# A change to a kernel

A Trainium2 kernel in Tile. Each change is traced through the code before it is run; then its result is given, and at the end why.

## The inputs

From the reference program:

~~~python
D_MODEL = 1024
BATCH = 1
SEQ = 512
DEPTH = 1
HEAD_DIM = 128
HEADS_PER_GROUP = 4
DILATION_GROUPS = ((128, 1), (512, 4), (2048, 16))
N_GROUPS = 3
ATT_WIDTH = HEADS_PER_GROUP * HEAD_DIM
QKV_WIDTH = N_GROUPS * ATT_WIDTH
BAND_BLOCK = 128
LRU_WIDTH = D_MODEL
LRU_BLOCKS = 16
LRU_BLOCK_DIM = LRU_WIDTH // LRU_BLOCKS
CONV_WIDTH = 4
LRU_C = 8.0
N_BRANCHES = 2
NORM_EPS = 1e-6
NEG_INF = -1e30
SPLIT_SIZES = (QKV_WIDTH, QKV_WIDTH, QKV_WIDTH, ATT_WIDTH, LRU_WIDTH, LRU_WIDTH, N_BRANCHES * D_MODEL)
IN_WIDTH = 3 * QKV_WIDTH + ATT_WIDTH + 2 * LRU_WIDTH + N_BRANCHES * D_MODEL
DEPTH_2 = 2
HEAD_DIM_2 = 64
GM_GROUPS = 4
GM_CHUNK = 128
GM_WIDTH = GM_GROUPS * HEAD_DIM_2
DA_HEADS = 4
DA_QK_DIM = HEAD_DIM_2 // 2
DA_V_DIM = HEAD_DIM_2
DA_QK_WIDTH = DA_HEADS * 2 * DA_QK_DIM
DA_WIDTH = DA_HEADS * DA_V_DIM
NSA_HEADS = 8
NSA_KV_GROUPS = 2
NSA_WIDTH = NSA_HEADS * HEAD_DIM_2
NSA_KV_WIDTH = NSA_KV_GROUPS * HEAD_DIM_2
CMP_LEN = 32
CMP_STRIDE = 16
SLC_LEN = 64
def setup_inputs(seed=0):
    out = dict(first_inputs(seed))
    for name, value in second_inputs(seed + 1).items():
        if name != "x":
            out[name + "_2"] = value
    return out
def setup_inputs(seed=0):
    import zlib
    import numpy as np
    out = dict(_drawn_inputs(seed))
    spreads = {}
    factors = {'b_mod': 4.075,
     'g_pre': 3.17,
     'conv_b': 6.705,
     'b_rg': 64.0,
     'b_ig': 52.069,
     'g_post': 3.913,
     'gm_ln_g_2': 8.0,
     'gm_b_s_2': 2.962,
     'da_lambda_2': 8.0,
     'da_sub_g_2': 6.299,
     'nsa_cmp_pe_2': 48.731}
    for name, (base, spread) in spreads.items():
        noise = np.random.default_rng([zlib.crc32(name.encode()), seed]).standard_normal(out[name].shape)
        drawn = base * np.exp(spread * noise) if base else spread * noise
        out[name] = __import__('jax').numpy.asarray(drawn.astype(out[name].dtype))
    for name, factor in factors.items():
        out[name] = (out[name] * factor).astype(out[name].dtype)
    return out
~~~

## The kernel

This version passes the check below. Parts that the changes do not touch are left out, as marked.

~~~python
import math
import numpy as np
import concourse.bass as bass
import concourse.tile as tile
from concourse import mybir
F32 = mybir.dt.float32
F32R = mybir.dt.float32r
AF = mybir.ActivationFunctionType
ALU = mybir.AluOpType
AX = mybir.AxisListType.X
S = 512
D = 1024
NT = 4
KD = 8
# ... lines 15 to 24 left out
NPC = _o
# ... lines 26 to 78 left out
class TagPool:
    def __init__(self, pool, bufs):
        self.pool, self.bufs = pool, bufs
    def tile(self, shape, dt, name, tag):
        return self.pool.tile(shape, dt, name=name, tag=tag, bufs=self.bufs[tag])
# ... lines 84 to 115 left out
        st, r = P.t(2), P.t(2)
        nc.vector.tensor_scalar(st, self.bc[hf][:, 0:2], 1.0 / D, EPS, op0=ALU.mult, op1=ALU.add)
        nc.gpsimd.tensor_tensor(r, st, P.mhalf.to_broadcast([128, 2]), op=ALU.pow)
# ... lines 119 to 124 left out
class NormMod(Norm):
    def __init__(self, P, xs, a, b):
# ... lines 127 to 129 left out
        self.keep, self.raw = False, []
    def step(self, c, hf):
        P, nc = self.P, self.P.nc
        hs = slice(hf * 256, (hf + 1) * 256)
        if hf == 0:
            self.hh.append(P.s(F32R))
            self.hl.append(P.s(F32R))
            if self.keep:
                self.raw.append(P.s())
        t = self.raw[c][:, hs] if self.keep else P.q()
        hi, lo = self.hh[c][:, hs], self.hl[c][:, hs]
# ... lines 141 to 152 left out
class Forms:
# ... lines 154 to 160 left out
    def sums(self):
# ... lines 162 to 166 left out
        self.t2, self.t3, self.t4 = ([[], []] for _ in range(3))
        four = [None, None]
        for k in range(4):
            t1, t2 = h.raw[k], h.raw[k + 4]
            b2 = b[:, k + 4:k + 5]
            x23 = [P.s(F32R) for _ in range(2)]
            if k % 2 == 0:
                four = [P.s(F32R) for _ in range(2)]
# ... lines 175 to 191 left out
    def over(self):
        P, h = self.P, self.h
        self.t1 = [[t[:, self.r] for t in a[0:4]] for a in (h.hh, h.hl)]
        for k in range(4):
            P.split(h.raw[k][:, self.l], self.t1[0][k], self.t1[1][k])
# ... lines 197 to 219 left out
        P, nc = self.P, self.P.nc
        hs = slice(hf * 256, (hf + 1) * 256)
        if hf == 0:
            t = P.q()
            nc.vector.scalar_tensor_tensor(t, self.xs[c][:, hs], P.col("final_g", c), self.bc[hf], op0=ALU.mult,
                                           op1=ALU.mult)
            nc.sync.dma_start(P.out[c * 128:(c + 1) * 128, hs], t)
            return
        t = self.scaled[c // 2]
        if c > 5:
            nc.vector.tensor_mul(t[:, c % 2], t[:, c % 2], self.bc[hf])
            nc.sync.dma_start(P.out[c * 128:(c + 1) * 128, hs], t[:, c % 2])
        elif c % 2:
            nc.vector.tensor_tensor(t, t, self.bc[hf][:, None, :].to_broadcast([128, 2, 256]), op=ALU.mult)
            nc.sync.dma_start(P.out[(c - 1) * 128:(c + 1) * 128, hs].rearrange("(a p) n -> p a n", a=2), t)
class Prog:
    def __init__(self, tc, A, out):
        self.tc, self.nc, self.A, self.out = tc, tc.nc, A, out
# ... lines 238 to 243 stand in the diff
        self.uid += 1
        return f"{p}{self.uid}"
    def s(self, dt=F32, shape=(128, 512)):
        return self.sp.tile(list(shape), dt, name=self.nm("s"), tag="s")
    def sm(self, shape=(128, 1280), dt=F32):
        return self.sp.tile(list(shape), dt, name=self.nm("sm"), tag="sm")
    def pT(self, shape=(128, 1280), dt=F32):
        return self.sp.tile(list(shape), dt, name=self.nm("pT"), tag="pT")
    def q(self, dt=F32, shape=(128, 256)):
        return self.sp.tile(list(shape), dt, name=self.nm("q"), tag="q")
    def t(self, n=8):
        return self.tp.tile([128, n], F32, name=self.nm("t"), tag="t")
    def acc(self):
        return self.pa.tile([128, 512], F32, name=self.nm("acc"), tag="acc")
    def att(self):
        return self.pt.tile([128, 512], F32, name=self.nm("att"), tag="att")
    def col(self, name, i=0, n=1):
        o = PC[name] + i
        return self.pc[:, o:o + n]
    def k(self, name, n, o=0):
        return self.cc[:, CC[name] + o:CC[name] + o + n]
    def evac(self, out, ps):
        self.flip ^= 1
        if self.flip:
# ... lines 268 to 284 stand in the diff
    def catch_up(self):
        for _ in range(3):
            if self.later:
                self.later.pop(0)()
    def pipeline(self, units, offs, dense=(), every=1, start=0, pin=()):
        dense = list(dense)
        for step in range(len(units) + max(offs)):
            if dense and step >= start and step % every == 0:
                f = dense.pop(0)
                if f:
                    f()
            for st, off in enumerate(offs):
                k = step - off
                if 0 <= k < len(units):
                    if step in pin:
                        with self.tc.issue_after(self.last_mm):
                            units[k][st]()
                    else:
                        units[k][st]()
        for f in dense:
            if f:
                f()
    def wload(self, pieces, kc, w):
        raw = self.wp.tile([128, kc, w], F32, name=self.nm("raw"), tag="raw")
        for c, ap in pieces:
            wd = ap.shape[1]
            self.nc.sync.dma_start(raw[:, :, c:c + wd], ap.rearrange("(k p) n -> p k n", p=128))
        return raw
# ... lines 313 to 322 left out
    def wsplit(self, src, shape):
        hi = self.wp.tile(shape, F32R, name=self.nm("hi"), tag="hi")
        lo = self.wp.tile(shape, F32R, name=self.nm("lo"), tag="lo")
# ... lines 326 to 331 left out
    def mm3(self, ps, hi, lo, xh, xl, kc):
        mm = self.nc.tensor.matmul
        for k in range(kc):
            mm(ps, hi[:, k, :], xh[k], start=(k == 0), stop=False)
        for k in range(kc):
            mm(ps, lo[:, k, :], xh[k], start=False, stop=False)
        for k in range(kc):
            self.last_mm = mm(ps, hi[:, k, :], xl[k], start=False, stop=(k == kc - 1)).ins
    def stepsF(self, pieces, w, kc, xh, xl, cb, view=None, att=()):
        st = {}
        def load():
            st["raw"] = self.wload(pieces, kc, w)
        def step(m):
            if not st:
                load()
            raw = st["raw"]
            src = raw[:, :, m * 128:(m + 1) * 128] if view is None else view(raw, m)
            hi, lo = self.wsplit(src, [128, kc, 128])
            ps = self.att() if m in att else self.acc()
# ... lines 351 to 357 stand in the diff
    def linF(self, *args, **kw):
        for f in self.stepsF(*args, **kw):
            f()
    def stepsT(self, pieces, w, xh, xl, cb, att=()):
        mm = self.nc.tensor.matmul
        st = {}
        def load():
            st["raw"] = self.wload(pieces, KD, w)
        def step(tb):
            if not st:
                load()
            if tb == 0:
                raw = st["raw"]
                st["ws"] = [self.wsplit(raw[:, 4 * a:4 * a + 4, :], [128, 4, w]) for a in range(2)]
            ws = st["ws"]
            ps = (self.att() if tb in [0] else self.acc())[:, 0:w]
            ts = slice(tb * 128, (tb + 1) * 128)
            for i, (x, part) in enumerate(((xh, 0), (xh, 1), (xl, 0))):
                for k in range(KD):
                    self.last_mm = mm(ps, x[k][:, ts], ws[k // 4][part][:, k % 4, :], start=(i == 0 and k == 0),
# ... lines 378 to 384 stand in the diff
    def linT(self, *args):
        for f in self.stepsT(*args):
            f()
    def head_loads(self, i):
        l, s = divmod(i, 3)
        if s == 1:
            w = self.A["w_in_2"][l]
            aps = w[:, 512:768], w[:, 768:1024]
        else:
            aps = self.A["ffn_w_gate_2"][l, s // 2][:, 0:256], self.A["ffn_w_up_2"][l, s // 2][:, 0:256]
        return [lambda ap=ap: self.wload([(0, ap)], KD, 256) for ap in aps]
    def head_prep(self, loads, alloc=None):
        self.pre = {}
        raws = {}
        def one(n):
            if n < 2:
                raws[n] = loads[n]()
            src = raws[n % 2][:, :, (n // 2) * 128:(n // 2 + 1) * 128]
# ... lines 403 to 405 left out
            else:
                parts = []
                for get in alloc[2 * n:2 * n + 2]:
                    w = 4 if get == self.s else KD
                    parts.append([get(shape=(128, w, 128), dt=F32R) for _ in range(KD // w)])
# ... lines 411 to 436 left out
    def head(self, cbs, xh, xl):
        self.head_half(1, xh, xl)
        for cb, (_, _, ps) in zip(cbs, self.done):
# ... lines 440 to 443 left out
    def tail(self, loads, xh, xl, upd, norm, steps=False, prep=None, wide={}, fill={}, early=0):
# ... lines 445 to 447 left out
        def operands(c, hf):
# ... lines 449 to 452 left out
            else:
                while len(ws) <= c // 2:
# ... lines 455 to 481 left out
        nxt = getattr(norm, "nxt", None)
# ... lines 483 to 531 left out
        if steps:
# ... lines 533 to 535 left out
    def mod_tasks(self, w_ap, cs, bias, dst):
        nc = self.nc
        st = {}
        def piece(k):
            def load(k):
                st[k] = self.ap_.tile([128, 1024], F32, name=self.nm("mraw"), tag="mraw")
                nc.sync.dma_start(st[k], w_ap[k * 128:(k + 1) * 128, :])
            def f():
                if k not in st:
                    load(k)
                if k == 0:
                    st["acc"] = self.ap_.tile([128, 1024], F32, name=self.nm("macc"), tag="macc")
                with self.tc.issue_after(self.last_mm):
                    if k == 0:
                        nc.vector.tensor_scalar(st["acc"], st[k], cs[:, 0:1], None, op0=ALU.mult)
                    else:
                        nc.vector.scalar_tensor_tensor(st["acc"], st[k], cs[:, k:k + 1], st["acc"],
                                                       op0=ALU.mult, op1=ALU.add)
            def ahead():
                if k not in st:
                    load(k)
            f.load = ahead
            return f
        def fin():
            acc = st["acc"]
            t = self.ap_.tile([128, 1024], F32, name=self.nm("mraw"), tag="mraw")
# ... lines 562 to 571 left out
    def half_tasks(self, l, i):
# ... lines 573 to 575 left out
        for h in range(2):
            st = {}
            def load(k, h=h, st=st):
                st[k] = self.s()
                o = i * D + h * 512
                nc.sync.dma_start(st[k], w[k * 128:(k + 1) * 128, o:o + 512])
            def piece(k, st=st, load=load):
                for n in range(k, min(k + 3, KD)):
                    if n not in st:
                        load(n)
# ... lines 586 to 588 left out
                        nc.vector.tensor_scalar(st["acc"], st[k], cs[:, 0:1], None, op0=ALU.mult)
                    else:
                        nc.vector.scalar_tensor_tensor(st["acc"], st[k], cs[:, k:k + 1], st["acc"], op0=ALU.mult,
                                                       op1=ALU.add)
# ... lines 593 to 596 left out
                        nc.tensor.matmul(ps[:, c:c + 1], st["acc"][:, c * 128:(c + 1) * 128], self.ones[:, 0:1],
                                         start=(c == 0), stop=(c == 3))
                nc.vector.tensor_tensor(dst[:, h * 4:h * 4 + 4], ps[:, 0:4], self.col("b_ada", l * 72 + i * 8 + h * 4, 4),
                                        op=ALU.add)
            out.append([lambda k=k, f=piece: f(k) for k in range(KD)] + [fin])
        return out
    def modcol(self, i):
        return self.mod[:, i * 8:(i + 1) * 8]
    def ada_tasks(self, l):
        out = []
        w = self.A["w_ada_2"][l]
        for i in range(9):
            out += self.mod_tasks(w[:, i * D:(i + 1) * D], self.cs[:, 8:16],
                                  self.col("b_ada", l * 72 + i * 8, 8), self.modcol(3 + 9 * l + i))
        return out
    def run(self):
        tc = self.tc
        with tc.tile_pool(name="cst", bufs=1) as self.cp, \
             tc.tile_pool(name="wts", bufs=1) as wp, \
             tc.tile_pool(name="ada", bufs=1) as ap_, \
             tc.tile_pool(name="tiny", bufs=24) as self.tp, \
             tc.tile_pool(name="work", bufs=1) as sp, \
# ... lines 619 to 627 stand in the diff
            for l in range(2):
                self.layer(l)
    def setup(self):
        nc, A, cp = self.nc, self.A, self.cp
        self.pc = cp.tile([128, NPC], F32, name="pc")
        nc.sync.dma_start(self.pc, A["pcol"])
        self.x = [cp.tile([128, 512], F32, name=f"x{c}") for c in range(KD)]
        for c in range(KD):
            nc.sync.dma_start(self.x[c], A["xT"][c * 128:(c + 1) * 128, :])
        self.cc = cp.tile([128, NCC], F32, name="cc")
        nc.sync.dma_start(self.cc[:, 0:128], A["cc"][:, 0:128])
        self.ident = self.k("ident", 128)
        self.ones = cp.tile([128, 128], F32, name="ones")
        nc.vector.memset(self.ones, 1.0)
        self.mhalf = cp.tile([128, 1], F32, name="mhalf")
        nc.vector.memset(self.mhalf, -0.5)
        self.euler = cp.tile([128, 1], F32, name="euler")
        nc.vector.memset(self.euler, math.e)
        self.cs = cp.tile([128, 16], F32, name="cs")
        t = self.t(16)
        nc.scalar.activation(t, self.col("c", 0, 16), AF.Tanh, scale=0.5)
        nc.vector.tensor_scalar(t, t, 1.0, 0.5, op0=ALU.add, op1=ALU.mult)
        nc.vector.tensor_mul(self.cs, t, self.col("c", 0, 16))
        self.mod = cp.tile([128, 21 * 8], F32, name="mod")
        self.der = cp.tile([128, 32], F32, name="der")
# ... lines 653 to 659 stand in the diff
        tot = {}
        for c in range(KD):
            eng = nc.gpsimd if c in (1, 4) else nc.vector
            sq = self.s()
            nc.scalar.activation(sq, self.x[c], AF.Square)
            if eng in tot:
                eng.tensor_tensor(tot[eng], tot[eng], sq, op=ALU.add)
            else:
                tot[eng] = sq
        ps = self.att()
        tot, part = tot[nc.vector], tot[nc.gpsimd]
        nc.vector.tensor_add(tot, tot, part)
        for b in range(NT):
            mm(ps[:, b:b + 1], tot[:, b * 128:(b + 1) * 128], self.ones[:, 0:1], start=True, stop=True)
        bc = self.att()
        for _ in range(1):
            mm(bc, self.ones, self.x[0], start=True, stop=True)
        r = self.t(4)
# ... lines 678 to 690 left out
        W = A["w_in"][0][:, 0:3072].rearrange("r (t g c) -> r t g c", t=2, g=3)[:, :, :, 0:128]
        raws, parts, cols, st, sums = [], [], {}, {}, {}
        done = [self.acc() if n < 2 else self.att() for n in range(6)]
        def weights(c):
            if c % 2 == 0:
                raws.append(self.wp.tile([128, 2, 2, 3, 128], F32, name=self.nm("raw"), tag="raw"))
                pair = [self.wp.tile([128, 2, 2, 2, 128], F32R, name=self.nm(n), tag=n) for n in ("hi", "lo")]
# ... lines 698 to 714 left out
        def modulation(c):
            acc = [None, None]
            apart = []
            for a in range(2):
                raw = (self.sm, self.pT)[(c * 2 + a) % 2]((128, 4, 2, 128))
                for j in range(2):
                    nc.sync.dma_start(raw[:, :, j, :], w[a * 512:(a + 1) * 512, j * D + c * 128:j * D + c * 128 + 128]
                                      .rearrange("(k p) n -> p k n", p=128))
                for k in range(4):
                    src = raw[:, k].rearrange("p j n -> p (j n)")
# ... lines 725 to 759 left out
        for c in range(KD + 1):
            if c < KD:
# ... lines 762 to 774 left out
                if c == 0:
                    with self.tc.issue_after(self.last_mm):
                        for _ in range(2):
# ... lines 778 to 786 left out
    def block1(self):
        nc, A = self.nc, self.A
        W = A["w_in"][0]
# ... lines 790 to 799 left out
        vt = {}
        oa = []
        sga = {}
        def proj_v(pair):
            for g in range(3):
                vt[g] = [self.s() for _ in range(2)]
                def cb(tb, ps, g=g):
                    nc.scalar.activation(vt[g][tb // 2][:, (tb % 2) * 256:(tb % 2) * 256 + 256], ps, AF.Copy)
# ... lines 808 to 810 left out
        def proj_qk(j):
            qk, steps = [], []
# ... lines 813 to 815 left out
            for g in range(3):
                r = []
                steps += self.stepsF(qk_pieces(j, g), 256, KD, hh, hl, lambda m, ps, r=r: cb(m, ps, r))
                qk.append(r)
            return qk, steps
# ... lines 821 to 825 left out
        def proj_ga(pair):
            self.linF([(0, W[:, 4608 + pair * 256:4608 + pair * 256 + 256])], 256, KD, hh, hl,
                      lambda m, ps: sga.update({pair * 2 + m: tsilu(ps)}))
        yh, yl = [], []
        def recurrent(p, att=(1,)):
            us, sg = [], []
            steps = self.stepsF([(0, W[:, 5120 + p * 256:5120 + p * 256 + 256])], 256, KD, hh, hl,
                                lambda m, ps: us.append(self.conv(p * 2 + m, ps)), att=att)
            steps += self.stepsF([(0, W[:, 6144 + p * 256:6144 + p * 256 + 256])], 256, KD, hh, hl,
                                 lambda m, ps: sg.append(tsilu(ps)), att=att)
            def scan():
                self.fg += self.lru(p, us, sg, yh, yl)
            return steps + [scan]
        def gate(store):
            def cb(m, ps):
                t = self.s()
                nc.scalar.activation(t, ps, AF.Tanh, scale=0.5)
                store[m] = t
            return cb
        tg = {}
        def proj_gate(p):
            tg[p] = {}
            return self.stepsF([(0, W[:, 7168 + p * 256:7168 + p * 256 + 256])], 256, KD, hh, hl, gate(tg[p]), att=(1,))
        qk = [[self.s(), self.s()] for _ in range(3)]
        for n in range(6):
            put(qk[n % 3][n // 3])(self.done[n])
        proj_v(0)
        proj_ga(0)
        for j in range(4):
            if j < 3:
                nqk, steps = proj_qk(j + 1)
            else:
# ... lines 858 to 864 stand in the diff
                self.lru_params()
            qk = nqk
        again(0, 3)
        def halved(src, hi, lo):
            nc.scalar.activation(hi, src, AF.Copy, scale=0.5)
            nc.vector.scalar_tensor_tensor(lo, src, 0.5, hi.bitcast(F32), op0=ALU.mult, op1=ALU.subtract)
        oh, ol = [], []
        for j in range(4):
            if j < 3:
                o2 = (self.sm if j < 2 else self.pT)((128, 2, 512), F32R)
                hi, lo = o2[:, 0, :], o2[:, 1, :]
            else:
                hi, lo = self.s(F32R), self.s(F32R)
            halved(oa[j], hi, lo)
            oh.append(hi)
            ol.append(lo)
        mh, ml = [], []
        for p in range(4):
            if p:
                for f in proj_gate(p):
                    f()
            ts = tg[p]
            def cb(m, ps, p=p, ts=ts):
                nc.vector.scalar_tensor_tensor(ts[m], ts[m], 1.0, ps, op0=ALU.add, op1=ALU.mult)
                nc.sync.dma_start(self.spill[p * 2 + m], ts[m])
            self.linF([(0, A["w_pa"][0][:, p * 256:p * 256 + 256])], 256, 4, oh, ol, cb, att=(1,))
# ... lines 891 to 897 stand in the diff
                      lambda m, ps: gate(tb)(p * 2 + m, ps), att=(1,))
        while self.fg:
            self.fg.pop(0)()
        again(3, 7)
        for p in range(4):
            def cb(m, ps):
                c = p * 2 + m
                m1 = self.s()
                nc.sync.dma_start(m1, self.spill[c])
                nc.vector.scalar_tensor_tensor(tb[c], tb[c], 1.0, ps, op0=ALU.add, op1=ALU.mult)
                nc.vector.tensor_add(m1, m1, tb[c])
                hi, lo = self.s(F32R), self.s(F32R)
                halved(m1, hi, lo)
                mh.append(hi)
                ml.append(lo)
            self.linF([(0, A["w_pb"][0][:, p * 256:p * 256 + 256])], 256, KD, yh, yl, cb, att=(1,))
        wo = A["w_o"][0]
        outs = []
# ... lines 916 to 919 left out
        prep = self.head_prep(self.head_loads(0), [self.sm] * 3 + [self.pT] * 2 + [self.s] * 3)
        wide = {}
        def widen(p, alloc):
            raw = self.wload([(0, wo[:, p * 256:p * 256 + 256])], KD, 256)
            for m in range(2):
                src = raw[:, :, m * 128:(m + 1) * 128]
                if alloc is None:
                    hi, lo = ([t[:, k, :] for k in range(KD)] for t in self.wsplit(src, [128, KD, 128]))
                else:
                    parts = [[self.s(F32R, (128, 4, 128)) for _ in range(2)] for _ in range(2)]
                    for a in range(2):
                        self.split(src[:, a * 4:a * 4 + 4, :], parts[0][a], parts[1][a])
                    hi, lo = ([t[k // 4][:, k % 4, :] for k in range(KD)] for t in parts)
                wide[p * 2 + m] = (hi, lo, mh, ml)
        ws = [None] * 2
        def narrow(p):
            ws[p] = self.wsplit(self.wload([(0, wo[512:1024, p * 256:p * 256 + 256])], 4, 256), [128, 4, 256])
        narrow(0)
        narrow(1)
        for p in range(2):
            self.linF([(0, wo[0:512, p * 256:p * 256 + 256])], 256, 4, mh[0:4], ml[0:4], cbo)
        widen(2, None)
        widen(3, 1)
        def last(c, hs, ps):
            if c < 4:
                nc.vector.tensor_add(outs[c][:, hs], outs[c][:, hs], ps)
            else:
# ... lines 947 to 952 stand in the diff
        self.h = self.layer_norm_spec(0)
        self.tail(ws, self.halves(mh[4:8]), self.halves(ml[4:8]), last, NormPost(self, outs, gp, self.h), prep=(),
                  wide=wide, fill={n: prep[i] for i, n in enumerate((2, 4, 5, 6))})
    def units1(self, j, qk, v, sga, oa):
        nc = self.nc
        sc = -(128.0 ** -0.5)
        jj = j % 2
        sh = {}
        def unit(i):
            n = (i + 1) * 128
            k0 = max(i - 1, 0)
            n0 = n - k0 * 128
            qs = slice(i * 128, (i + 1) * 128)
            tot = n0 + 2 * n
            nb = tot // 128
            segs = ((0, k0, n0, self.mk[0][:, 256 - n0:256]), (1, 0, n, self.mk[1][:, 512 - n:]),
                    (2, 0, n, self.mk[2][:, 512 - n:]))
            u = {}
            def score():
                sm = u["p"] = self.sm()
                mx = self.t(4)
                off = 0
                for g, kb, ng, mask in segs:
                    ps = self.att()[:, 0:ng]
                    nc.tensor.matmul(ps, qk[g][0][:, qs], qk[g][1][:, kb * 128:kb * 128 + ng], start=True, stop=True)
                    nc.vector.tensor_tensor_reduce(sm[:, off:off + ng], ps, mask, scale=sc, scalar=BIG, op0=ALU.add,
# ... lines 979 to 982 left out
                nc.scalar.activation(sm[:, 0:tot], sm[:, 0:tot], AF.Exp, bias=mn, scale=-1.0, accum_out=l)
                nc.vector.reciprocal(r, l)
                nc.gpsimd.tensor_scalar(sm[:, 0:tot], sm[:, 0:tot], r, 1.0, op0=ALU.mult, op1=ALU.mult)
            def trans():
                pT = u["pT"] = self.pT()
                for b0 in range(0, nb, 4):
# ... lines 989 to 993 left out
                    nc.scalar.activation(pT[:, b0 * 128:b1 * 128], tp[:, 0:(b1 - b0) * 128], AF.Copy)
            def pv():
# ... lines 996 to 998 left out
                for g, kb, ng, _ in segs:
                    for kk in range(kb, kb + ng // 128):
                        o = (kk % 2) * 256 + jj * 128
                        nc.tensor.matmul(sh["o"][:, qs], v[g][kk // 2][:, o:o + 128],
                                         u["pT"][:, b * 128:(b + 1) * 128], start=(b == 0), stop=(b == nb - 1))
                        b += 1
                if i == NT - 1:
                    o = self.s()
                    nc.vector.tensor_mul(o, sh["o"], sga[j])
                    oa.append(o)
# ... lines 1009 to 1056 left out
    def lru(self, p, us, sg, yh, yl):
        nc = self.nc
        st = [{}, {}]
        pair = {}
        def gates(m):
            c = p * 2 + m
            d = st[m]
            if m == 0:
                pair["s2"] = self.sm((128, 2, 512))
            pr, pi = self.att(), self.att()
            nc.tensor.matmul(pr, self.bd[0][c], us[m], start=True, stop=True)
            nc.tensor.matmul(pi, self.bd[1][c], us[m], start=True, stop=True)
# ... lines 1069 to 1079 left out
        def root():
            pair["sq"] = self.pT((128, 2, 512))
            nc.scalar.activation(pair["sq"], pair["s2"], AF.Sqrt)
        def scan(m):
            d = st[m]
            xin, q = d["ti"], d["q"]
            nc.vector.scalar_tensor_tensor(xin, xin, 1.0, us[m], op0=ALU.add, op1=ALU.mult)
# ... lines 1087 to 1090 left out
        def out(m):
            h = st[m]["q"]
            if p * 2 + m in (2, 3, 4):
                h2 = (self.sm if p == 1 else self.pT)((128, 2, 512), F32R)
# ... lines 1095 to 1103 left out
    def layer_norm_spec(self, i):
# ... lines 1105 to 1107 left out
        der = self.cp.tile([128, 16], F32, name=f"der{i}", tag="dern", bufs=2)
# ... lines 1109 to 1111 left out
        nm = NormMod(self, self.x, der[:, 0:8], md[0])
        nm.i = i
        nm.gate = der[:, 8:16]
        nm.keep = s != 1
        return nm
    def upd(self, gate):
        def f(c, hs, ps):
            x = self.x[c][:, hs]
            self.nc.vector.scalar_tensor_tensor(x, ps, gate[:, c:c + 1], x, op0=ALU.mult, op1=ALU.add)
        return f
    def layer(self, l):
        nc, A = self.nc, self.A
        self.pr = self.cp.tile([128, NPR], F32, name=f"pr{l}", tag="pr")
        nc.sync.dma_start(self.pr, A["prow"][l].partition_broadcast(128))
        for s in range(3):
            h = self.h
            nxt = self.layer_norm_spec(3 * l + s + 1) if 3 * l + s < 5 else NormFinal(self)
            if s == 1:
                self.mix(l, h.hh, h.hl, h.gate, nxt)
            else:
# ... lines 1132 to 1139 stand in the diff
        nc, A = self.nc, self.A
        wg, wu, wd = (A[f"ffn_w_{n}_2"][l, s // 2] for n in ("gate", "up", "down"))
        hh, hl = h.hh, h.hl
        upd = self.upd(h.gate)
        full = slice(0, S)
        mm = nc.tensor.matmul
        forms = Forms(self, h)
        nth = [0]
        def a_tiles():
            out = []
            for _ in range(2):
                pool = (self.sm, self.pT, self.sm, self.pT, self.sm)[nth[0] % 5]
                nth[0] += 1
                out.append(pool((128, 2, 2, 256), F32R))
            return out
        def act(pg, pu, dst, f):
            t = self.s()
            nc.scalar.activation(t, pg, AF.Tanh, scale=0.5)
            nc.vector.scalar_tensor_tensor(t, t, 1.0, pg, op0=ALU.add, op1=ALU.mult)
            nc.vector.tensor_mul(t, t, pu)
            self.split(t.rearrange("p (a n) -> p a n", a=2), dst[0][:, :, f, :], dst[1][:, :, f, :])
        def both(w4):
            hi, lo = (self.wp.tile([128, 4, 256], F32R, name=self.nm(n), tag=n) for n in ("hi", "lo"))
# ... lines 1163 to 1173 left out
        def parts():
            return [self.wp.tile([128, 4, 256], F32R, name=self.nm(n), tag=n) for n in ("hi", "lo")]
        def seven(f, dst):
# ... lines 1177 to 1184 left out
            def sums():
                p21, p22 = u["u"]
                u["s1"] = [self.s(shape=(128, 2, 256)) for _ in range(2)]
# ... lines 1188 to 1246 left out
        def down(f0, f1, aa):
            kc = f1 - f0
            out = []
            for p in range(4):
                u = {}
                def load(u=u, p=p):
                    u["w"] = self.piece(wd[f0 * 128:f1 * 128, p * 256:(p + 1) * 256], kc)
                def split(u=u):
                    u["p"] = [t[:, 0:kc, :] for t in parts()]
                    self.split(u["w"], *u["p"])
                def run(u=u, p=p):
                    hi, lo = u["p"]
                    for m in range(2):
                        cs = slice(m * 128, m * 128 + 128)
                        ps = self.att()
                        for i, (w, x) in enumerate(((hi, 0), (lo, 0), (hi, 1))):
                            for k in range(kc):
                                mm(ps.rearrange("p (a n) -> p a n", a=2), w[:, k, cs], aa[k // 2][x][:, :, k % 2, :],
                                   start=(i == k == 0), stop=(i == 2 and k == kc - 1))
                        upd(p * 2 + m, full, ps)
                out.append((load, split, run))
# ... lines 1268 to 1278 left out
        for m in range(2):
            ms = slice(m * 128, m * 128 + 128)
            ps = []
            for r in range(2):
                hi, lo = (self.wp.tile([128, KD, 128], F32R, name=self.nm(n), tag=n) for n in ("hi", "lo"))
                if r == 0:
                    self.split(rg[:, :, ms], hi, lo)
                else:
                    for a in range(2):
                        self.split(ru[a][:, :, ms], hi[:, 4 * a:4 * a + 4, :], lo[:, 4 * a:4 * a + 4, :])
                p = self.acc() if r == 0 else self.att()
                self.mm3(p, hi, lo, hh, hl, KD)
                ps.append(p)
            act(*ps, aa[1], m)
        forms.over()
        i = 3 * l + s + 1
        steps, before = [], down(0, 4, aa)
        for f0, f1 in ((4, 8), (8, 12), (12, 16), (16, 18), (18, 22)):
            aa = []
            def dst(aa=aa):
                aa.append(a_tiles())
                return aa[-1]
            new = []
            for f in range(f0, f1, 2):
                new += seven(f, dst)
            steps += new[0:2] + before + new[2:]
# ... lines 1305 to 1311 stand in the diff
        tasks += [lambda: None] * 4 + [due] * (due is not None)
        for n in range(-2 * ahead, len(steps)):
            for st, k in enumerate((n + 2 * ahead, n + ahead, n)):
                if 0 <= k < len(steps):
                    steps[k][st]()
            if n >= 0 and n % 2 == 0:
                for _ in range(2):
                    if tasks:
                        tasks.pop(0)()
        for f in tasks:
            f()
        prep = None
        if i < 6:
            prep = self.head_prep(self.head_loads(i), [self.s] * 8)
        ah, al = ([[aa[k // 2][x][:, hf, k % 2, :] for k in range(4)] for hf in range(2)] for x in range(2))
        self.tail([lambda p=p: self.piece(wd[18 * 128:22 * 128, p * 256:(p + 1) * 256], 4) for p in range(4)], ah, al, upd,
                  nxt, prep=prep, early=4)
    def rot(self, i):
        r = [self.s(), self.s()]
# ... lines 1331 to 1335 left out
        hi, lo, x = self.s(F32R), self.s(F32R), self.s()
# ... lines 1337 to 1343 left out
            nc.tensor.matmul(p2, turn, lo, start=False, stop=True)
            nc.vector.tensor_mul(out, p2, cs[1])
        def total():
            nc.vector.tensor_tensor(out, out, x, op=ALU.add)
            then()
        self.later += [products, total]
    def mix(self, l, hh, hl, gate, nxt):
        nc, A = self.nc, self.A
        W = A["w_in_2"][l]
        self.flip = 1
        wo = A["w_out_2"][l]
        lam_init = 0.8 - 0.6 * math.exp(-0.3 * l)
        G = {}
        turns = self.cp.tile([128, 256], F32R, name=f"turn{l}", tag="turn")
        self.turn = {}
        for i, hd in enumerate((32, 64)):
            self.turn[hd] = turns[:, i * 128:(i + 1) * 128]
            nc.gpsimd.tensor_copy(self.turn[hd], self.k(f"p{hd}", 128))
        cs32 = self.rot(1)
# ... lines 1363 to 1369 stand in the diff
            def spread():
                hi, lo = self.s(F32R), self.s(F32R)
                nc.scalar.activation(hi, t, AF.Copy)
                nc.vector.tensor_sub(lo, t, hi.bitcast(F32))
                dr = [self.dp.tile([128, 512], F32, name=self.nm("dr")) for _ in range(2)]
                for d, part in zip(dr, (hi, lo)):
                    nc.sync.dma_start(d, part.bitcast(F32))
                for a in range(2):
                    d = dst[2 * j + a]
                    for n, o in enumerate(order):
                        rows = slice(n * 32, n * 32 + 32)
                        if isinstance(d, list):
                            for m in range(2):
                                r = a * 64 + m * 32
                                nc.sync.dma_start(d[m][rows, :], dr[o][r:r + 32, :])
                        else:
                            nc.sync.dma_start(d[rows, :, :], dr[o][a * 64:(a + 1) * 64, :]
                                              .rearrange("(m p) n -> p m n", m=2))
            self.rope(ps, 32, cs32, t, spread)
# ... lines 1389 to 1401 left out
        d_c.load()
        d_d.load()
        self.head([lambda ps, n=n: stack(ps, n // 2, (dq, dk)[n % 2], ((0, 1, 0), (0, 0, 1))[n % 2]) for n in range(4)],
# ... lines 1405 to 1411 left out
        y0 = [self.s() for _ in range(NT)]
        nlam = self.diff_lambda(l, lam_init)
        units = []
        for i in range(NT):
            units += self.diff_units(l, i, dq, dk, dv, nlam, lam_init, y0[i][:, 256:512])
        kt, vt, qt, qn = [], [], [], []
        st = {}
        half = slice(0, 64), slice(64, 128)
        def keys(ps):
            t = self.s()
            def parts():
                kk, lo = [self.s(F32R), self.s(F32R)], [self.s(F32R), self.s(F32R)]
                for g in range(2):
                    nc.gpsimd.memset(lo[g][half[1 - g], :].bitcast(F32), 0.0)
                    for a in (g, 1 - g):
                        nc.scalar.activation(kk[g][half[a], :], t[half[g], :], AF.Copy)
                    nc.vector.tensor_sub(lo[g][half[g], :], t[half[g], :], kk[g][half[g], :].bitcast(F32))
                kt.append((kk, lo))
            self.rope(ps, 64, st["cs"], t, parts)
# ... lines 1431 to 1441 stand in the diff
                    nc.vector.tensor_sub(qq[g][half[1 - g], :], t[half[g], :], hi.bitcast(F32))
                qt.append(qq)
                qn.append(t)
            self.rope(ps, 64, st["cs"], t, parts)
        def rot64():
            st["cs"] = self.rot(0)
        def scales():
            nc.vector.tensor_scalar(gt, gt, 1.0, 0.5, op0=ALU.add, op1=ALU.mult)
        d_k = self.stepsF([(0, W[:, 2048:2176]), (128, W[:, 2304:2432])], 256, KD, hh, hl, lambda m, ps: keys(ps))
        d_q = [self.stepsF([(0, W[:, 1280 + jp * 128:1408 + jp * 128]), (128, W[:, 1536 + jp * 128:1664 + jp * 128])],
                           256, KD, hh, hl, lambda m, ps: queries(ps),
                           view=lambda raw, m: raw.rearrange("p k (g j d) -> p k j g d", g=2, j=2)[:, :, m])
               for jp in range(2)]
        d_v = lin_t((2176, 2432), 3, put(vt))
        ck, cv = (self.compress(l, i, G[i], kb, vb) for i in range(2))
        v, ws, u, *gm = self.gmlp(l, lin_t, y0)
        c0, c1, s0, s1, m0, m1 = gm
        vt.extend([self.s(), self.s()])
# ... lines 1460 to 1463 left out
        while self.later:
            self.catch_up()
        self.pipeline(units, [0, 2, 3, 4, 5], dense[1:], 1, pin=range(1))
# ... lines 1467 to 1476 left out
        while self.later:
            self.catch_up()
        upd = self.upd(gate)
        def wload2(p):
            raw = self.wp.tile([128, 4, 256], F32, name=self.nm("raw"), tag="raw")
            for g in range(2):
                nc.sync.dma_start(raw[g * 64:(g + 1) * 64, :, :],
                                  wo[512 + g * 256:768 + g * 256, p * 256:(p + 1) * 256]
                                  .rearrange("(j d) n -> d j n", j=4))
            return raw
# ... lines 1487 to 1489 left out
        zh, zl = ([[None] * 4 for _ in range(2)] for _ in range(2))
        cm = [self.cmp_unit(a, qn, kb, gt) for a in range(2)]
        units = [[f[0], lambda: None, f[1]] for f in cm]
        for i in [0, 1, 3, 2]:
            units += self.nsa_units(i, qt, kt, vt, vb, gt, cm[i // 2][2], zh, zl)
        last = self.tail([lambda p=p: wload2(p) for p in range(4)], zh, zl, upd, nxt, steps=True)
        dense = [f for p in range(4) for f in d_out(p)]
        self.pipeline(units, [0, 3, 2], dense + [None] * 5 + last[0:8], 1, start=2)
        for f in last[8:]:
            f()
    def im2col(self, l, kv, ps):
        nc = self.nc
        g4 = self.sm((128, 16, 2, 31))
# ... lines 1503 to 1512 left out
    def compress(self, l, kv, gf, kb, vb):
# ... lines 1514 to 1517 left out
        st = {}
        def first(a):
# ... lines 1520 to 1522 left out
            raw = self.wload([(0, w1[a * 1024:(a + 1) * 1024, :])], KD, 256)
            for k in range(KD):
                jj = a * 8 + k
                nc.tensor.matmul(ph[k % 2], gf[:, jj, :], raw[:, k, :], start=(jj < 2), stop=(jj > 13))
            if a == 1:
                h, t = [self.q(shape=(62, 256)) for _ in range(2)]
# ... lines 1529 to 1568 left out
    def cmp_unit(self, a, qn, kb, gt):
# ... lines 1570 to 1596 left out
        def turn():
# ... lines 1598 to 1600 left out
            u["pT"] = self.s(shape=(128, 2, 2, 128))
            nc.vector.tensor_copy(u["pT"].rearrange("p i j q -> p (i j q)"), tp)
        return [score, turn, u]
    def nsa_units(self, i, qt, kt, vt, vb, gt, cm, yh, yl):
# ... lines 1605 to 1612 left out
        def compressed():
            sh["o"] = self.att()
            for j in range(4):
                a, jj = divmod(j, 2)
                nc.tensor.matmul(sh["o"][:, j * 128:(j + 1) * 128], vb[:, jj * 128:(jj + 1) * 128], cm["pT"][:, i % 2, a],
                                 start=(j == 0), stop=False)
        def unit(br, g):
            u = {}
            def score():
                mn, ls = self.t(4), self.t(4)
                u["p"] = []
                for j in range(4):
                    ps = self.att()
                    q = qt[j][g]
# ... lines 1627 to 1640 left out
            def turn():
                pts = sh.setdefault(g, [])
                pts.clear()
                for b in range(i + 1):
# ... lines 1645 to 1648 left out
                    if b % 2 == 0:
                        pT = (self.sm, self.pT)[g]((128, 2, 512))
                    self.evac(pT[:, b % 2, :], tp)
                    pts.append(pT[:, b % 2, :])
            def values():
# ... lines 1654 to 1657 left out
                for b in range(i + 1):
                    for e in range(2):
                        c = (b % 2) * 256 + br * 128 + e * 64
                        nc.tensor.matmul(sh["o"][e * 64:(e + 1) * 64, :], vt[b // 2][:, c:c + 64], sh[e][b], start=False,
# ... lines 1662 to 1679 left out
    def diff_lambda(self, l, lam_init):
        nc = self.nc
        lf = self.pr[:, PR["lam"]:PR["lam"] + 128].rearrange("p (a b d) -> p a b d", a=2, b=2)
        pr = self.tp.tile([128, 2, 32], F32, name=self.nm("lf"), tag="lf", bufs=1)
# ... lines 1684 to 1692 left out
    def diff_units(self, l, i, dq, dk, dv, nlam, lam_init, y):
# ... lines 1694 to 1699 left out
        def unit(h):
            u = {}
            def score():
                pp = []
                mn, ls = self.t(2), self.t(2)
                for m in range(2):
                    ps = self.att()
                    q, k = (t[h][m][0:96, :] if isinstance(t[h], list) else t[h][0:96, m, :] for t in (dq, dk))
# ... lines 1708 to 1719 left out
            def trans():
# ... lines 1721 to 1723 left out
                u["pT"] = self.s()
                self.evac(u["pT"][:, 0:n], tp[:, 0:n])
            def pv():
# ... lines 1727 to 1729 left out
                for b in range(i + 1):
                    c = (b % 2) * 256 + h * 64
                    nc.tensor.matmul(o[:, h * 64:(h + 1) * 64], u["pT"][:, b * 128:(b + 1) * 128],
# ... lines 1733 to 1769 left out
        st = {}
# ... lines 1771 to 1821 left out
    I = {k: np.ascontiguousarray(v) for k, v in inputs.items()}
# ... lines 1823 to 1841 left out
~~~

## The check

Each version is built for the chip and then run in the instruction-level simulator with its race detector on. The run must end, and the outputs must be finite and agree with the reference within bounds. A version can fail by a data race, a semaphore race, a deadlock, NaN or inf, wrong values, a read of memory that it has not written, or a refusal by the build. The simulator fills memory that was never written with NaN and refuses most reads of bytes that still belong to an earlier tile. Tile gives a tile its slot at its first write; tiles of one tag take their slots in the order in which the code first writes them, while other ready work may be reordered; a deadlock over slots is found when the kernel is built.

## Change 1, to the kernel above

~~~diff
--- before.py
+++ after.py
@@ -238,6 +238,7 @@
         self.uid = 0
         self.bg, self.fg = [], []
         self.flip = 0
+        self.credit = 0.0
         self.hold = (0, None)
         self.later = []
     def nm(self, p):
@@ -268,17 +269,19 @@
             self.nc.scalar.activation(out, ps, AF.Copy)
         else:
             self.nc.vector.tensor_copy(out, ps)
-    def tick(self, n=1):
+    def tick(self, us):
         for _ in range(2):
             if self.fg:
                 self.fg.pop(0)()
-        for _ in range(n):
+        self.pace(us)
+    def pace(self, us):
+        self.credit += us / 4.8
+        while self.credit >= 1:
+            self.credit -= 1
             if self.bg:
                 self.bg.pop(0)()
-                for f in self.bg[0:2]:
-                    if hasattr(f, "load"):
-                        f.load()
-                        break
+            for f in [f for f in self.bg[0:3] if hasattr(f, "load")][0:2]:
+                f.load()
     def flush(self):
         while self.bg:
             self.bg.pop(0)()
@@ -351,7 +354,7 @@
             self.mm3(ps, hi, lo, xh, xl, kc)
             self.catch_up()
             cb(m, ps)
-            self.tick()
+            self.tick(0.7 * kc)
         out = Steps(lambda m=m: step(m) for m in range(w // 128))
         out.load = load
         return out
@@ -378,7 +381,7 @@
                                       stop=(i == 2 and k == KD - 1)).ins
             self.catch_up()
             cb(tb, ps)
-            self.tick()
+            self.tick(0.0112 * w)
         out = Steps(lambda tb=tb: step(tb) for tb in range(NT))
         out.load = load
         return out
@@ -619,9 +622,9 @@
              tc.tile_pool(name="dram", bufs=1, space=bass.MemoryType.DRAM) as self.dp, \
              tc.tile_pool(name="pacc", bufs=2, space=bass.MemoryType.PSUM) as self.pa, \
              tc.tile_pool(name="patt", bufs=6, space=bass.MemoryType.PSUM) as self.pt:
-            self.sp = TagPool(sp, {"s": 40, "q": 10, "sm": 3, "pT": 2})
+            self.sp = TagPool(sp, {"s": 38, "q": 10, "sm": 3, "pT": 2})
             self.wp = TagPool(wp, {"raw": 2, "hi": 4, "lo": 4})
-            self.ap_ = TagPool(ap_, {"macc": 1, "mraw": 2})
+            self.ap_ = TagPool(ap_, {"macc": 1, "mraw": 3})
             self.spill = [self.dp.tile([128, 512], F32, name=f"spill{c}") for c in range(KD)]
             self.setup()
             self.block1()
@@ -653,7 +656,7 @@
         self.bg += self.mod_tasks(A["w_mod"][0][:, 2 * D:3 * D], self.cs[:, 0:8], self.col("b_mod", 16, 8),
                                   self.modcol(2))
         self.bg += self.ada_tasks(0)
-        self.bg += self.ada_tasks(1)[0:45]
+        self.bg += self.ada_tasks(1)[0:27]
     def first_norm(self):
         nc, A, mm = self.nc, self.A, self.nc.tensor.matmul
         w = A["w_mod"][0]
@@ -858,7 +861,10 @@
                 *steps, scan = recurrent(0, ())
                 steps[3] = lambda f=steps[3]: (f(), scan())
                 steps += proj_gate(0)
-            self.pipeline(self.units1(j, qk, dict(vt), sga, oa), (0, 2, 4), steps[0:5] + [None] + steps[5:], 1, 0)
+            units = self.units1(j, qk, dict(vt), sga, oa)
+            for u in units:
+                u[0] = lambda f=u[0]: (f(), self.pace(6.0))
+            self.pipeline(units, (0, 2, 4), steps[0:5] + [None] + steps[5:], 1, 0)
             if j == 1:
                 proj_v(1)
                 proj_ga(1)
@@ -891,7 +897,6 @@
         for p in range(1, 4):
             for f in recurrent(p):
                 f()
-                self.tick()
         tb = {}
         for p in range(4):
             self.linF([(0, W[:, 8192 + p * 256:8192 + p * 256 + 256])], 256, KD, hh, hl,
@@ -947,6 +952,7 @@
                 if hs.start == 0:
                     outs.append(self.s())
                 nc.scalar.activation(outs[c][:, hs], ps, AF.Copy)
+        print("left", len(self.bg))
         self.flush()
         gp = self.der[:, 16:24]
         nc.vector.tensor_mul(gp, self.modcol(2), self.col("g_post", 0, 8))
@@ -1132,8 +1138,8 @@
                 self.ffn7(l, s, h, nxt)
             self.h = nxt
     def piece(self, ap, kc):
-        self.turns = (getattr(self, "turns", -1) + 1) % 3
-        raw = self.ap_.tile([128, 4, 256], F32, name=self.nm("pc"), tag=("mraw", "mraw", "macc")[self.turns])[:, 0:kc, :]
+        self.turns = (getattr(self, "turns", -1) + 1) % 4
+        raw = self.ap_.tile([128, 4, 256], F32, name=self.nm("pc"), tag=("mraw", "mraw", "mraw", "macc")[self.turns])[:, 0:kc, :]
         self.nc.sync.dma_start(raw, ap.rearrange("(k p) n -> p k n", p=128))
         return raw
     def ffn7(self, l, s, h, nxt):
@@ -1305,7 +1311,7 @@
             before = down(f0, f1, aa)
         ahead = 3
         tasks, due = [], None
-        for c in ((5, 6) if s == 0 else (7, 8)) if l == 0 else ():
+        for c in ((3, 4, 5) if s == 0 else (6, 7, 8)) if l == 0 else ():
             for *pieces, fin in self.half_tasks(1, c):
                 tasks += pieces[0:4] + [due] * (due is not None) + pieces[4:]
                 due = fin
@@ -1363,7 +1369,7 @@
         dv = [self.s(), self.s()]
         ada = lambda tag: lambda: self.ap_.tile([128, 2, 512], F32, name=self.nm("st"), tag=tag)
         two = (128, 2, 512)
-        dq = [ada("mraw")(), ada("mraw")(), ada("macc")(), [self.s() for _ in range(2)]]
+        dq = [ada(tag)() for tag in ("mraw", "mraw", "macc", "mraw")]
         dk = [self.pT(two), self.pT(two), self.sm(two), [self.s() for _ in range(2)]]
         def stack(ps, j, dst, order):
             t = self.s()
@@ -1431,11 +1437,8 @@
         def queries(ps):
             t = self.s()
             def parts():
-                if len(qt) < 3:
-                    q2 = self.ap_.tile([128, 2, 512], F32R, name=self.nm("st"), tag=("mraw", "mraw", "macc")[len(qt)])
-                    qq = [q2[:, g, :] for g in range(2)]
-                else:
-                    qq = [self.s(F32R), self.s(F32R)]
+                q2 = self.ap_.tile([128, 2, 512], F32R, name=self.nm("st"), tag=("mraw", "mraw", "macc", "mraw")[len(qt)])
+                qq = [q2[:, g, :] for g in range(2)]
                 for g in range(2):
                     hi = qq[g][half[g], :]
                     nc.scalar.activation(hi, t[half[g], :], AF.Copy)
~~~

### Trace

Step 1. Hunks in order.
- `Prog.__init__`: adds the host number `credit`.
- `tick(us)` / `pace(us)`: background tasks pop by credit, and up to two of the next three tasks are preloaded (tag mraw).
- `stepsF`, `stepsT`: pass 0.7*kc and 0.0112*w.
- Pools: tag s 40 -> 38, mraw 2 -> 3.
- `ada_tasks(1)[0:45]` -> `[0:27]`.
- block1: `u[0]` wrapped with `pace(6.0)`; the bare `self.tick()` after each recurrent step is removed; a host `print` is added.
- `piece`: cycle of four tags, mraw three times then macc.
- ffn7: half tasks (3,4,5)/(6,7,8) in place of (5,6)/(7,8).
- mix: `dq[3]` moves from two s tiles to one mraw tile; the fourth `queries` tile likewise.

Step 2. Space. An s tile is 512*4 = 2048 B per partition, so two fewer give back 4096 B. An mraw tile is 1024*4 = 4096 B, so one more takes 4096 B. The net is 0 B. `[128, 2, 512]` in F32 or F32R is also 4096 B, and so is `piece`'s `[128, 4, 256]`. The sum closes unchanged.

Step 3. Does the new preload exhaust mraw? In `mod_tasks`, eight pieces and a `fin` make nine tasks. Middle trip: piece 3 is popped and reads its tile, then the next three are 4, 5, 6 and the first two are loaded. Live: two. Edge: piece 7 popped, next is [fin, p0', p1'], where `[...][0:2]` loads p0' and p1'. `fin` then takes the third mraw for `t`. Three slots hold, and `macc` is taken by p0' only when it is popped, after `fin`. The tiles are loaded and consumed in the same order. `flush` pops the rest without preloading, and `if k not in st` avoids double loads. This closes. `self.last_mm` is set by `mm3` or by `stepsT` before the first pop in their ticks. Its earlier assignment lies in omitted lines, but `first_norm` already uses it.

Step 4. Are all modulation columns of layer 1 written? 27 tasks / 9 = 3 columns, i = 0, 1, 2. FFN s=0 adds 3, 4, 5 and s=2 adds 6, 7, 8. Columns 3 to 5 belong to layer 1's middle sublayer and 6 to 8 to its last. The trailing `for f in tasks: f()` drains everything before the tail. Covered: 0 to 8, each once.

Step 5. Does deleting `self.tick()` strand foreground tasks? Each projection step still pops two. A recurrent call has four such steps, hence eight pops, against the visible gates x2, root, scan x2, out x2 of one lru. Remaining ones run in the eight `tb` steps and in `while self.fg`, before `yh` is read. s count at the end of the tb steps: hh/hl 16, yh/yl pairs 0, 1, 5, 6, 7 = 10 (pairs 2, 3, 4 are in sm/pT), tb 8, total 34. Earlier in that phase: 16 + 6 + us/sg 4 + a few gate temporaries + the first tb. The gate lines are partly omitted, but nothing printed puts this over 38.

Step 6. mix: `dq` becomes mraw, mraw, macc, mraw, exactly the three plus one slots. `isinstance(d, list)` is false for `dq[3]`, so `d[rows, :, :]` is written through the rearranged path, and the reader takes `t[h][0:96, m, :]`. Shapes agree. `dk[3]` remains a list. The queries tiles use the same tags once more. The fourth waits for a `dq` tile as its three predecessors do, and all four heads are read through the last `diff_units`. `qq[g]` is `q2[:, g, :]`, [128, 512], as before. No new fault is visible here; s demand in mix falls by two at each place.

Step 7. `piece` with four turns: three mraw and one macc buffers rotate in the same period as their slots, so four pieces can be in flight, one more than before. Fine.

Step 8. s fell by two everywhere, yet only mix was relieved. The question is whether a tail outside mix needs more than 38. Take the tail of ffn7 at l=0, s=2, so i = 3. `if i < 6: prep = self.head_prep(self.head_loads(i), [self.s] * 8)`. In `head_prep`, `w = 4 if get == self.s else KD` and `[get(shape=(128, w, 128), dt=F32R) for _ in range(KD // w)]`: each s entry yields two tiles. Four n take `alloc[2*n:2*n+2]`, so eight entries give 16 s tiles, 4*128*4 = 2048 B each.

Step 9. `nxt` is `layer_norm_spec(3)`; layer 1's first sublayer has s = 0, and `nm.keep = s != 1` is True. `NormMod.step` at `hf == 0` appends one hh, one hl and one raw per c. Eight c give 24 s tiles. All 24 are needed afterwards: hh/hl as operands of the next FFN, raw by `Forms` (`h.raw[k]`, `h.raw[k + 4]`). Sum: 16 + 24 = 40. The old pool had exactly 40; the new one has 38.

Step 10. Can the 16 weight tiles be released before the last norm tile is written? The next sublayer calls `head`, which starts with `self.head_half(1, xh, xl)` and iterates `self.done` tuples of three, the last being ps. Half 1 multiplies the same prepared weights with the second half of hh/hl, and a contraction over D needs all eight hh chunks. So the weights stay live past every hf=0 norm step. Conversely raw and hh are not released until the next FFN. Whichever of the two groups is written first, two tiles wait for a slot whose release depends on instructions behind them. The body of `head_half` and the placing of prep in `tail` are omitted; the reuse of the weights by half 1 is read from `head` and the tuple.

Step 11. Check against other tails. FFN s=0: next keep is False, 16 + 16 = 32. block1's tail: prep has three s entries = 6, norm 24, `outs` 8, total 38, exactly full. Only the i=3 tail exceeds, by two, and the agreement of 40 with the old constant supports the count.

Step 12. Weighing. mraw preloading, modulation coverage, the dq shape and the space all close. The s count does not: 40 simultaneous tiles in 38 slots at the end of layer 0's second FFN. That is a cycle over slots and is independent of timing, so it is expected to be found as the kernel is built. What remains uncertain is the omitted body of `head_half`.

Verdict before the run: it deadlocks (chance of passing: 17 in 100).

### Result

The version deadlocked.

~~~text
DeadlockException: Deadlock detected!
Tile pc3069_17241 (needed by I-17242, InstDMACopy from kernel.py::1143) is waiting for a slot of tag 'macc' of pool 'ada' (bufs=1); all of that tag's slots are held by pc3059_17221.
Tile hi3060_17223 (needed by I-17225, InstActivation from kernel.py::324) is waiting for a slot of tag 'hi' of pool 'wts' (bufs=4); all of that tag's slots are held by hi3043_17077, hi3046_17106, hi3050_17143, hi3053_17172.
Tile der5_20549 (needed by I-20550, InstTensorScalarPtr from kernel.py::1115) is waiting for a slot of tag 'dern' of pool 'cst' (bufs=2); all of that tag's slots are held by der3_13069, der4_16902.
Tile pc3068_17239 (needed by I-17240, InstDMACopy from kernel.py::1143) is waiting for a slot of tag 'mraw' of pool 'ada' (bufs=3); all of that tag's slots are held by pc3058_17219, pc3062_17227, pc3065_17233.
Tile raw3122_17651 (needed by I-17652, InstDMACopy from kernel.py::314) is waiting for a slot of tag 'raw' of pool 'wts' (bufs=2); all of that tag's slots are held by raw3057_17217, raw3091_17409.
Tile s3006_16751 (needed by I-16755, InstActivation from kernel.py::150) is waiting for a slot of tag 's' of pool 'work' (bufs=38); all of that tag's slots are held by s2927_16413, s2928_16414, s2929_16415, s2930_16416, s2933_16441, s2934_16442, s2935_16443, s2936_16444, s2944_16484, s2945_16485, s2946_16486, s2947_16487, s2955_16532, s2956_16533, s2957_16534, s2958_16535, s2976_16653, s2977_16654, s2978_16655, s2979_16659, s2980_16660, s2981_16661, s2985_16684, s2986_16685, s2987_16686, s2988_16690, s2989_16691, s2990_16692, s2993_16713, s2994_16714, s2995_16715, s2997_16721, s2998_16722, s29 [cut]
Tile acc3045_17081 (needed by I-17082, InstMatmult from kernel.py::338) is waiting for a slot of tag 'acc' of pool 'pacc' (bufs=2); all of that tag's slots are held by acc3009_16757, acc3011_16759.
If the tiles on a line above must be live at the same time, raise bufs= for their tag or give some of them another tag.
[cut]
~~~

## Trying a fix

Steps 8 to 10 found it. Tile s3006_16751, wanted at kernel.py::150 inside NormMod.step, lies between der3_13069 and der4_16902, so in the i = 3 tail; 38 s slots are held (list cut). The repair can move two prepared tiles elsewhere; one sm slot is idle there.

~~~diff
--- before.py
+++ after.py
@@ -1329,5 +1329,5 @@
         prep = None
         if i < 6:
-            prep = self.head_prep(self.head_loads(i), [self.s] * 8)
+            prep = self.head_prep(self.head_loads(i), [self.sm if i == 3 else self.s] + [self.s] * 7)
         ah, al = ([[aa[k // 2][x][:, hf, k % 2, :] for k in range(4)] for hf in range(2)] for x in range(2))
         self.tail([lambda p=p: self.piece(wd[18 * 128:22 * 128, p * 256:(p + 1) * 256], 4) for p in range(4)], ah, al, upd,
~~~

One sm tile of 4096 B, inside its 5120 B slot, replaces two s tiles: 14 + 24 = 38. Of the 22 a_tiles, the last four hold two sm and two pT, so the third sm slot frees after down(16, 18). The block1 tail already parks prepared weights in sm. Space is unchanged. Remaining risks are an omitted sm use in this tail and a later fault hidden in layer 1, though the same code in layer 0 got its slots. Chance of passing: 83 in 100.

The patched version passed the check.

The run confirms that freeing two s slots in the i = 3 tail ends the deadlock; the patched version was not run on a chip. The patch cures the fault and keeps the change whole. It gives up an idle sm slot until the head has read the weight. "22 a_tiles" and "one sm slot is idle there" rest partly on left-out lines. "The same code in layer 0" is false for the last tail, which takes `NormFinal`.

## Why change 1 failed

Tiles that must be live at the same time need a slot each, whatever the order in time. The rule comes from the count in the code and from the message's own line about raising `bufs=` or giving some tiles another tag. Before the change the pool's 40 s slots equalled the tail's need, which protected these lines without one to spare. The waits on `hi`, `raw`, `acc`, `mraw`, `macc` and `dern` belong to later-numbered instructions and are likely consequences.

On a chip. The build stops while the instructions are being ordered, so no program exists and nothing reaches a chip.

The trace in hindsight. The trace's forecast was right, and Steps 8 to 10 decided it.

Step 11's "total 38, exactly full" for block1's tail omits the 8 s tiles of `widen(3, 1)` and the 16 of `mh`/`ml`; how many are live together is not settled by printed lines. Its "Only the i=3 tail exceeds" was not established there, since mix's tail towards norm 2, also with raw kept, was not counted. The patched version passed with 38 slots, so both tails fit.

Step 3's "loaded and consumed in the same order" is false at the end of a column: `p0'` and `p1'` are loaded before the tile `t` of `fin` is written, yet `fin` uses `t` before they are read. This is harmless, because `t` needs only the slot of piece 7, which has been read by then.

Step 10 rested on the omitted `head_half` body, and Step 5 on omitted lru lines. The patched version keeps mraw at 3, the preloading and the new `dq` and `queries` tiles, which supports the closings of Steps 3, 6 and 7 in the simulator.

To carry over. When a change lowers a tag's `bufs`, count that tag's simultaneously live tiles at every place that uses the tag, not only where the change moved tiles off it. Here the place was a tail that prepares the next weights while norm tiles are written. A count equal to the old constant leaves no slot to give away.
